# A change to a kernel

A Trainium2 kernel in raw Bass for eight cores. Each change is traced through the code before it is run; then its result is given, and at the end why.

## The inputs

From the reference program:

~~~python
D_MODEL = 1024
BATCH = 8
SEQ = 2048
DEPTH = 2
DEC_BATCH = 128
DEC_SEQ = 1
PAST_LEN = 16384
PAGE_SIZE = 128
N_EVEN = (DEPTH + 1) // 2
N_ODD = DEPTH // 2
D_POOL = D_MODEL // 2
POOL_WINDOWS = (2, 4, 8, 16)
N_POOL_GROUPS = len(POOL_WINDOWS)
POOL_GROUP = D_POOL // N_POOL_GROUPS
POOL_HIST = max(POOL_WINDOWS) - 1
D_CONV = D_MODEL // 2
CONV_WIDTH = 3
CONV_HIST = CONV_WIDTH - 1
D_IN_EVEN = D_POOL + 3 * D_CONV
D_MIX_EVEN = D_POOL + D_CONV
D_GATE = D_MODEL
CHUNK = 128
N_SG_HEADS = 8
SG_HEAD = D_GATE // N_SG_HEADS
D_FF = -(-8 * D_MODEL // (3 * 256)) * 256
EPS = 1e-6
kernel_name = "hybrid_pool_shortconv_chunkgmlp_decode_step"
def setup_inputs(seed: int = 0) -> dict:
    key = jax.random.key(seed)
    ks = jax.random.split(key, 24)
    nrm = lambda k, shape, s: jax.random.normal(k, shape, jnp.float32) * s
    return {
        "x_prompt": nrm(ks[0], (BATCH, SEQ, D_MODEL), 1.0),
        "x_sample": nrm(ks[1], (DEC_BATCH, DEC_SEQ, D_MODEL), 1.0),
        "state_pool": nrm(ks[2], (N_EVEN, DEC_BATCH, POOL_HIST, D_POOL), 1.0),
        "state_conv": nrm(ks[3], (N_EVEN, DEC_BATCH, CONV_HIST, D_CONV), 1.0),
        "norm_mix": 1.0 + nrm(ks[4], (DEPTH, D_MODEL), 0.05),
        "norm_ffn": 1.0 + nrm(ks[5], (DEPTH, D_MODEL), 0.05),
        "norm_final": 1.0 + nrm(ks[6], (D_MODEL,), 0.05),
        "w_in_even": nrm(ks[7], (N_EVEN, D_MODEL, D_IN_EVEN), D_MODEL ** -0.5),
        "w_pool": nrm(ks[8], (N_EVEN, N_POOL_GROUPS, POOL_GROUP, POOL_GROUP), POOL_GROUP ** -0.5),
        "pool_scale": 1.0 + nrm(ks[9], (N_EVEN, D_POOL), 0.1),
        "conv_w": nrm(ks[10], (N_EVEN, CONV_WIDTH, D_CONV), CONV_WIDTH ** -0.5),
        "w_out_even": nrm(ks[11], (N_EVEN, D_MIX_EVEN, D_MODEL), D_MIX_EVEN ** -0.5),
        "w_in_odd": nrm(ks[12], (N_ODD, D_MODEL, 2 * D_GATE), D_MODEL ** -0.5),
        "norm_sg": 1.0 + nrm(ks[13], (N_ODD, D_GATE), 0.05),
        "w_s": nrm(ks[14], (N_ODD, N_SG_HEADS, CHUNK, CHUNK), CHUNK ** -0.5),
        "b_s": 1.0 + nrm(ks[15], (N_ODD, N_SG_HEADS, CHUNK), 0.1),
        "w_out_odd": nrm(ks[16], (N_ODD, D_GATE, D_MODEL), D_GATE ** -0.5),
        "ffn_w_gate": nrm(ks[17], (DEPTH, D_MODEL, D_FF), D_MODEL ** -0.5),
        "ffn_w_up": nrm(ks[18], (DEPTH, D_MODEL, D_FF), D_MODEL ** -0.5),
        "ffn_w_down": nrm(ks[19], (DEPTH, D_FF, D_MODEL), D_FF ** -0.5),
    }
~~~

## The kernel

This version passes the check below. Parts that the changes do not touch are left out, as marked.

~~~python
import contextlib
import numpy as np
import concourse.bass as bass
import concourse.mybir as mybir
from concourse.bass_utils import run_bass_kernel_spmd
F32 = mybir.dt.float32
BF16 = mybir.dt.bfloat16
ALU = mybir.AluOpType
AF = mybir.ActivationFunctionType
AX = mybir.AxisListType
NCORES = 8
D = 1024
KC = 8
SEQ = 2048
NS = 16
T = SEQ + NS
DFF = 2816
NJ = DFF // 128
EPS = 1e-6
WINS = (2, 4, 8, 16)
W = 344
NT = 6
PL = W - NS
TU = ((0, 512), (512, 512), (1024, 512), (1536, 256), (1792, 272))
NB = 17
WSLOT = 4096
NWSLOT = 3
GROUPS = ((8, 8, 6), (6, 8, 8))
def prompt_width(n):
    return PL if n == NT - 1 else W
def ffn_groups(l):
    gs, j = [], 0
    for n in GROUPS[l]:
        gs.append(list(range(j, j + n)))
        j += n
    return gs
def dn_parts(chunks):
    half = (len(chunks) + 1) // 2
    return [chunks[:half], chunks[half:]]
# ... lines 40 to 47 left out
    def ffn(l):
        for g, chunks in enumerate(ffn_groups(l)):
            for jj in range(chunks[0] // 2, chunks[-1] // 2 + 1):
                plan.append((f"gu{l}_{jj}", 2 * KC * 256))
            for i, part in enumerate(dn_parts(chunks)):
                plan.append((f"dn{l}_{g}_{i}", len(part) * 1024))
# ... lines 54 to 67 left out
def _kmajor(w):
    C = w.shape[1]
    return w.reshape(KC, 128, C).transpose(1, 0, 2)
def pack_weights(inp):
    plan, offs, tot = weight_plan()
    out = np.empty((128, tot), np.float32)
    def put(name, arr):
        o, n = offs[name]
        a = np.ascontiguousarray(arr).reshape(128, -1)
        assert a.shape[1] == n, (name, a.shape, n)
        out[:, o:o + n] = a
# ... lines 79 to 89 left out
    for l in range(2):
        wg, wu, wd = inp["ffn_w_gate"][l], inp["ffn_w_up"][l], inp["ffn_w_down"][l]
        for jj in range(NJ // 2):
            g_ = _kmajor(wg[:, jj * 256:(jj + 1) * 256])
            u_ = _kmajor(wu[:, jj * 256:(jj + 1) * 256])
            put(f"gu{l}_{jj}", np.stack([g_, u_], axis=1))
        for g, chunks in enumerate(ffn_groups(l)):
            for i, part in enumerate(dn_parts(chunks)):
                r0, nch = part[0] * 128, len(part)
# ... lines 99 to 108 left out
VC_NMIX = 0
VC_NFFN = 16
VC_NFIN = 32
VC_PSCALE = 40
VC_CONVW = 44
NVEC = 56
def pack_vecs(inp):
    v = np.empty((128, NVEC), np.float32)
    def cols(a):
        return a.reshape(-1, 128).T
    v[:, VC_NMIX:VC_NMIX + 16] = cols(inp["norm_mix"].reshape(-1))
    v[:, VC_NFFN:VC_NFFN + 16] = cols(inp["norm_ffn"].reshape(-1))
    v[:, VC_NFIN:VC_NFIN + 8] = cols(inp["norm_final"])
    v[:, VC_PSCALE:VC_PSCALE + 4] = cols(inp["pool_scale"][0])
    v[:, VC_CONVW:VC_CONVW + 12] = cols(inp["conv_w"][0].reshape(-1))
    return v
class Mark:
    counted = False
    def __init__(self, sem):
        self.sem = sem
        self.value = {}
        self.n = 0
    def inc(self, *key):
        self.n += 1
        assert self.value.setdefault(key, self.n) == self.n, key
        return self.sem, 1
    def at(self, *key):
        return self.sem, self.value[key] if Mark.counted else 1
class Walk:
    def wait_ge(self, *a, **k):
        return self
    then_inc = matmul = activation = tensor_tensor = scalar_tensor_tensor = wait_ge
    tensor_scalar = tensor_reduce = tensor_copy = memset = affine_select = dma_start = wait_ge
def build_program():
    plan, offs, WTOT = weight_plan()
    nc = bass.Bass("TRN2", target_bir_lowering=False)
    def din(name, shape):
        return nc.dram_tensor(name, list(shape), F32, kind="ExternalInput").ap()
    def dout(name, shape):
        return nc.dram_tensor(name, list(shape), F32, kind="ExternalOutput").ap()
# ... lines 149 to 165 left out
    with contextlib.ExitStack() as st:
        def sb(name, n, dt, parts=128):
            return st.enter_context(nc.sbuf_tensor(name, [parts, n], dt))[:]
        def sem(name):
            return st.enter_context(nc.semaphore(name))
# ... lines 171 to 173 left out
        R1 = sb("R1", 8704, F32)
        ring = [sb(f"wring{i}", WSLOT, BF16) for i in range(NWSLOT)]
        Z = sb("Z", 3840, F32)
# ... lines 177 to 191 left out
        banks = [st.enter_context(nc.psum_tensor(f"bank{i}", [128, 512], F32))[:] for i in range(8)]
        epsc, nhalf = small[:, 33:34], small[:, 32:33]
        def xs(c, n):
            return x[:, (n * KC + c) * W:(n * KC + c + 1) * W]
        def hs(k, c0, w):
            return h[:, k * T + c0:k * T + c0 + w]
        def ms(s, c0, w):
            return mix[:, s * T + c0:s * T + c0 + w]
        def vec(i):
            return vecs[:, i:i + 1]
        P = [R1[:, g * (16 + T):(g + 1) * (16 + T)] for g in range(4)]
# ... lines 203 to 205 left out
        Zb = Z.bitcast(BF16)
# ... lines 207 to 217 left out
        sqtot = [Zb[:, 3440 + i * W:3440 + (i + 1) * W] for i in range(2)]
        gbuf = [Z[:, 2064 + i * 512:2064 + (i + 1) * 512] for i in range(2)]
        rsb = [Z[:, 3088 + i * W:3088 + (i + 1) * W] for i in range(2)]
        gv = mix[:, 1 * T:1 * T + 2048].bitcast(F32)
        vt2 = [mix[:, (2 + i) * T:(2 + i) * T + 2048].bitcast(F32) for i in range(2)]
        junk = mix[:, 0:1024]
        bsr = Z[:, 0:1024]
        vout = Z[0:16, 1024:2048]
        vN = R1.bitcast(BF16)
        SPECIAL = {"v_1": mix[:, 6 * T:6 * T + WSLOT], "u_0": mix[:, 4 * T:4 * T + WSLOT]}
# ... lines 228 to 231 left out
        load_of = {name: sum(slot_of[p] == slot_of[name] for p in ringed[:i + 1]) for i, name in enumerate(ringed)}
        def wt(name):
            if name in SPECIAL:
                return SPECIAL[name]
            return ring[slot_of[name]][:, 0:offs[name][1]]
        def landed(name):
            if name in SPECIAL:
                return s_own[name], 16
            return s_ring[slot_of[name]], 16 * load_of[name]
        s_x = [sem(f"x{n}_landed") for n in range(NT + 1)]
        s_in = {k: sem(f"{k}_landed") for k in ("vecs", "invc", "hp", "hc", "ws00", "wpool", "wsT", "gv", "bs")}
        s_store = {k: sem(f"{k}_stored") for k in ("ps", "pp", "conv", "v", "y")}
        mm = Mark(sem("product_done"))
        sqa, root, pcopy = Mark(sem("squares_by_act")), Mark(sem("root_made")), Mark(sem("p_copied"))
        conva, pooled, statea = Mark(sem("conv_by_act")), Mark(sem("pooled_scaled")), Mark(sem("states_by_act"))
        silu, gelv, gelu, pres = (Mark(sem("silu_done")), Mark(sem("v_by_act")), Mark(sem("u_gelu_done")),
                                  Mark(sem("last_x_times_gain")))
        sqv, scaled, convv, diff = (Mark(sem("squares_by_dve")), Mark(sem("h_scaled")), Mark(sem("conv_by_dve")),
                                    Mark(sem("pool_diff_done")))
        xacc, prod, vnorm, biased, gated, setv = (Mark(sem("x_added")), Mark(sem("gate_times_up")), Mark(sem("v_by_dve")),
                                                  Mark(sem("bias_added")), Mark(sem("gated")), Mark(sem("setup_by_dve")))
        sqp, psum, setp, vpow, fin = (Mark(sem("squares_by_pool")), Mark(sem("pool_sum_done")), Mark(sem("setup_by_pool")),
                                      Mark(sem("v_root_done")), Mark(sem("y_by_pool")))
        marks = (mm, sqa, root, pcopy, conva, pooled, statea, silu, gelv, gelu, pres, sqv, scaled, convv, diff,
                 xacc, prod, vnorm, biased, gated, setv, sqp, psum, setp, vpow, fin)
        FREED = {"p": (pcopy, "p"), "bx": (convv, "y"), "bc": (convv, "cc"), "bb": (convv, "bb"), "pm": (pooled, "pm"),
                 "n": (scaled, "n"), "x": (xacc, "x"), "g": (silu, "g"), "up": (prod, "up"), "v": (gelv, "v"),
                 "u": (gelu, "u"), "gm": (gated, "gm")}
        bank_of = {}
        turn = {"held": {}, "i": 0, "n": 0}
        def bank(*key):
            return banks[bank_of.get(key, 0)]
        UNITS = [(g, k) for k in range(NT) for g in (3, 2, 1, 0)]
# ... lines 265 to 277 left out
        def lag_units(it):
            return [it - 3] if it >= 3 else []
        def has_norm(stage):
            return stage in ("o0", "d0", "o1", "d1")
        def side_of(n):
            return () if n < 3 else (1, 4) if n < NT - 1 else (1, 4, 6)
        GCOL = {"s0": VC_NMIX, "o0": VC_NFFN, "d0": VC_NMIX + 8, "o1": VC_NFFN + 8}
        def tensor(E):
            turn["held"], turn["i"], turn["n"] = {}, 0, 0
            def open_bank(*key, nb=8, own=False):
                if own:
                    b = 6 + turn["n"] % 2
                    turn["n"] += 1
                else:
                    b = turn["i"] % nb
                    turn["i"] += 1
                old = turn["held"].get(b)
                if old:
                    by, what = FREED[old[0]]
                    E.wait_ge(*by.at(what, *old[1:]))
                turn["held"][b] = key
                bank_of[key] = b
                return banks[b]
            def chain(bk, w, pairs, *key):
                for i, (a, b) in enumerate(pairs):
                    ins = E.matmul(bk[:, 0:w], lhsT=a, rhs=b, start=(i == 0), stop=(i == len(pairs) - 1))
                ins.then_inc(*mm.inc(*key))
            def cols(Wt, c, stride, nk=KC):
                return [Wt[:, k * stride + c:k * stride + c + 128] for k in range(nk)]
            def ones_product(stage, n, own=True):
                bk = open_bank("n", stage, n, own=own)
                if stage == "s0":
                    E.wait_ge(*sqa.at(stage, n, 6))
                    E.wait_ge(*(sqv if n == 0 else sqp).at(stage, n, 7))
                    chain(bk, W, [(ones, s) for s in sq0], "n", stage, n)
                elif stage == "d1" and n == NT - 1:
                    E.wait_ge(*sqa.at(stage, n, 7))
                    E.wait_ge(*sqp.at(stage, n, 5))
                    i = (n * KC) % 6
                    chain(bk, W, [(ones, sqtot[n % 2]), (ones, sqone[(n * KC + 6) % 6]), (ones, sqone[(n * KC + 7) % 6])],
                          "n", stage, n)
                else:
                    E.wait_ge(*sqp.at(stage, n, 7))
                    chain(bk, W, [(ones, sqtot[n % 2])], "n", stage, n)
            def pool_product(un, nb=8):
                g, k = UNITS[un]
                bk = open_bank("pm", un, nb=nb)
                E.wait_ge(*diff.at(un))
                chain(bk, W, [(wpool[:, g * 128:(g + 1) * 128], ms(g, k * W, W))], "pm", un)
# ... lines 327 to 355 left out
            def out_proj(stage, prefix):
                left = [21, 22, 23] if stage == "o0" else []
                for n in range(NT):
                    for m in range(KC):
# ... lines 360 to 363 left out
                        if n == 0 and m % 4 == 0:
                            E.wait_ge(*landed(f"{prefix}_{m // 4}"))
                        if n == 0 and m == 0:
                            if stage == "o0":
                                E.wait_ge(*convv.at("bb", 3, NT - 1))
                                E.wait_ge(*pooled.at("pm", 20))
                            else:
                                E.wait_ge(*gated.at("gm", 7, 4))
                        if n == NT - 1 and m == 0 and stage == "o0":
                            E.wait_ge(*pooled.at("pm", 23))
                        chain(bk, W, [(l_, ms(k, n * W, W)) for k, l_ in enumerate(cols(Wt, (m % 4) * 128, 512))],
                              "x", stage, n, m)
                        if left:
                            pool_product(left.pop(0), nb=6)
            def ffn(l, before):
                late = 0
                for g, chunks in enumerate(ffn_groups(l)):
                    for jj in range(chunks[0] // 2, chunks[-1] // 2 + 1):
                        Wt = wt(f"gu{l}_{jj}")
                        for n in range(NT):
                            for ch in range(2):
                                for i, part in enumerate(("g", "up")):
                                    bk = open_bank(part, l, jj, n, ch, nb=6)
                                    if n == 0 and ch == 0 and i == 0:
                                        E.wait_ge(*landed(f"gu{l}_{jj}"))
                                    if g == 0 and jj == 0 and ch == 0 and i == 0:
                                        E.wait_ge(*scaled.at("n", before, n))
                                    chain(bk, W, [(Wt[:, i * 2048 + k * 256 + ch * 128:i * 2048 + k * 256 + ch * 128 + 128],
                                                   hs(k, n * W, W)) for k in range(KC)], part, l, jj, n, ch)
                                late += 1
                                if late == 3:
                                    ones_product(before, NT - 1)
                    tail = g == len(GROUPS[l]) - 1
                    stage = f"d{l}" if tail else f"d{l}_{g}"
                    parts = dn_parts(chunks)
                    for n in range(NT):
                        for m in range(KC):
                            if tail and n and m == (4 if l else 6):
                                ones_product(stage, n - 1)
                            bk = open_bank("x", stage, n, m, nb=6)
                            if n == 0 and m == 0:
                                E.wait_ge(*landed(f"dn{l}_{g}_0"))
                                E.wait_ge(*landed(f"dn{l}_{g}_1"))
                                E.wait_ge(*prod.at("up", l, chunks[-1] // 2, NT - 1, 1))
                            pairs = []
                            for i, part in enumerate(parts):
                                Wt = wt(f"dn{l}_{g}_{i}")
                                for o, c in enumerate(part):
                                    pairs.append((Wt[:, o * 1024 + m * 128:o * 1024 + (m + 1) * 128],
                                                  ms(c - chunks[0], n * W, W)))
                            chain(bk, W, pairs, "x", stage, n, m)
            out_proj("o0", "out0")
            ffn(0, "o0")
            for i in range(NB):
                nt = 128 if i < 16 else NS
                for hf in range(2):
                    bk = open_bank("v", i, hf, nb=6)
                    if i == 0:
                        E.wait_ge(*landed(f"v_{hf}"))
                    if i == 1 and hf == 0:
                        ones_product("d0", NT - 1)
# ... lines 425 to 457 left out
        def scalar(E):
            def squares0(n):
                if n >= 1:
                    E.wait_ge(*mm.at("n", "s0", n - 1))
                E.wait_ge(s_x[n], 16)
                for c in (0, 1, 3, 4, 6):
                    if n == 0 and c == 4:
                        E.wait_ge(s_x[NT], 16)
                    E.activation(out=sq0[c], in_=xs(c, n), func=AF.Square).then_inc(*sqa.inc("s0", n, c))
            def make_root(stage, n, to=None):
                bk = bank("n", stage, n)[:, 0:W]
                E.wait_ge(*mm.at("n", stage, n))
                E.activation(out=bk, in_=bk, func=AF.Ln, bias=epsc).then_inc(*root.inc("ln", stage, n))
                E.wait_ge(*root.at("ln", stage, n))
                E.activation(out=bk if to is None else to, in_=bk, func=AF.Exp,
                             scale=-0.5).then_inc(*root.inc("n", stage, n))
            def pool_scale(un):
                g, k = UNITS[un]
                E.wait_ge(*mm.at("pm", un))
                E.activation(out=ms(g, k * W, W), in_=bank("pm", un)[:, 0:W], func=AF.Copy,
                             scale=vec(VC_PSCALE + g)).then_inc(*pooled.inc("pm", un))
            def square(stage, n, m):
                s = n * KC + m
                if s >= 6:
                    o = s - 6
                    on, om = o // KC, o % KC
                    if stage == "d1" and on == NT - 1 and om >= 6:
                        E.wait_ge(*mm.at("n", stage, on))
                    else:
                        E.wait_ge(*sqp.at(stage, on, om if om else 1))
                E.wait_ge(*xacc.at("x", stage, n, m))
                E.activation(out=sqone[s % 6], in_=xs(m, n), func=AF.Square).then_inc(*sqa.inc(stage, n, m))
# ... lines 490 to 493 left out
            for what, a, b in first_stage():
# ... lines 495 to 503 left out
                else:
# ... lines 505 to 534 left out
                    else:
# ... lines 536 to 541 left out
                        E.activation(out=hsg[:, :, 2:3],
                                     in_=cc[:, PL + 2:PL + 18].rearrange("p (s o) -> p s o", o=1),
                                     func=AF.Copy).then_inc(*conva.inc("hc", j, n))
                    for un in lag_units(it):
                        pool_scale(un)
                    it += 1
            def x_squares(stage, hold=6):
                left = [21, 22, 23] if stage == "o0" else []
                for n in range(NT):
                    for m in range(KC):
                        if n and m == hold:
                            make_root(stage, n - 1, rsb[(n - 1) % 2] if stage == "d1" and side_of(n - 1) else None)
                        square(stage, n, m)
                        if stage == "d1" and m in side_of(n):
                            E.wait_ge(*sqa.at(stage, n, m))
                            E.activation(out=xs(m, n), in_=xs(m, n), func=AF.Copy,
                                         scale=vec(VC_NFIN + m)).then_inc(*pres.inc(n, m))
                        if left:
                            pool_scale(left.pop(0))
            def ffn(l, before):
                late = i = 0
                for g, chunks in enumerate(ffn_groups(l)):
                    for jj in range(chunks[0] // 2, chunks[-1] // 2 + 1):
                        for n in range(NT):
                            for ch in range(2):
                                if i >= 2:
                                    E.wait_ge(*prod.at(l, i - 2))
                                E.wait_ge(*mm.at("g", l, jj, n, ch))
                                E.activation(out=gbuf[i % 2][:, 0:W], in_=bank("g", l, jj, n, ch)[:, 0:W],
                                             func=AF.Silu).then_inc(*silu.inc("g", l, jj, n, ch))
                                i += 1
                                late += 1
                                if late == 3:
                                    make_root(before, NT - 1)
                x_squares(f"d{l}", 4 if l else 6)
            x_squares("o0")
            ffn(0, "o0")
            for i in range(NB):
# ... lines 580 to 585 left out
                for hf in range(2):
                    E.wait_ge(*mm.at("v", i, hf))
                    E.activation(out=vt[:, hf * 512:(hf + 1) * 512], in_=bank("v", i, hf)[0:nt, :],
                                 func=AF.Gelu).then_inc(*gelv.inc("v", i, hf))
                E.wait_ge(*gelv.at("v", i, 1))
                if i:
                    E.wait_ge(*vnorm.at("ms", i - 1))
                E.activation(out=junk[0:nt], in_=vt, func=AF.Square,
                             accum_out=ssv[0:nt, i:i + 1]).then_inc(*gelv.inc("ss", i))
# ... lines 595 to 613 left out
        def vector(E):
            def scale(stage, n, c):
                if c == 0:
                    E.wait_ge(*root.at("n", stage, n))
                ins = E.scalar_tensor_tensor(out=hs(c, n * W, W), in0=xs(c, n), scalar=vec(GCOL[stage] + c),
                                             in1=bank("n", stage, n)[:, 0:W], op0=ALU.mult, op1=ALU.mult)
                ins.then_inc(*(scaled.inc("n", stage, n) if c == KC - 1 else scaled.inc(stage, n, c)))
            def finish(n, c):
                if c in side_of(n):
                    return
                if c == 0:
                    E.wait_ge(*root.at("n", "d1", n))
                r = rsb[n % 2] if side_of(n) else bank("n", "d1", n)[:, 0:W]
                E.scalar_tensor_tensor(out=xs(c, n), in0=xs(c, n), scalar=vec(VC_NFIN + c), in1=r, op0=ALU.mult,
                                       op1=ALU.mult).then_inc(*(scaled.inc("n", "d1", n) if c == KC - 1
                                                                else scaled.inc("y", n, c)))
            def pool_diff(un):
                g, k = UNITS[un]
                wdw, c0, pw = WINS[g], k * W, prompt_width(k)
                S = prb[un % 2]
# ... lines 634 to 703 left out
            def add_x(stage, n, m):
                E.wait_ge(*mm.at("x", stage, n, m))
                E.tensor_tensor(out=xs(m, n), in0=bank("x", stage, n, m)[:, 0:W], in1=xs(m, n),
                                op=ALU.add).then_inc(*xacc.inc("x", stage, n, m))
            def x_tiles(stage, hold=6):
                todo = []
                for n in range(NT):
                    for m in range(KC):
                        if n and m == hold:
                            todo += [(n - 1, c) for c in range(KC)]
                        add_x(stage, n, m)
                        if m != hold:
                            for (t, c) in todo[:2]:
                                finish(t, c) if stage == "d1" else scale(stage, t, c)
                            del todo[:2]
                return todo
            def ffn(l, before, todo):
                late = i = 0
                for g, chunks in enumerate(ffn_groups(l)):
                    for jj in range(chunks[0] // 2, chunks[-1] // 2 + 1):
                        for n in range(NT):
                            for ch in range(2):
                                E.wait_ge(*mm.at("up", l, jj, n, ch))
                                E.wait_ge(*silu.at("g", l, jj, n, ch))
                                E.tensor_tensor(out=ms(2 * jj + ch - chunks[0], n * W, W),
                                                in0=bank("up", l, jj, n, ch)[:, 0:W], in1=gbuf[i % 2][:, 0:W],
                                                op=ALU.mult).then_inc(*prod.inc("up", l, jj, n, ch))
                                prod.value[l, i] = prod.n
                                i += 1
                                late += 1
                                for t, c in todo[:3]:
                                    scale(before, t, c)
                                del todo[:3]
                                if late == 3:
                                    todo += [(NT - 1, c) for c in range(KC)]
                    tail = g == len(GROUPS[l]) - 1
                    if tail:
                        todo = x_tiles(f"d{l}", 4 if l else 6)
                    else:
                        for n in range(NT):
                            for m in range(KC):
                                add_x(f"d{l}_{g}", n, m)
                    if l == 0 and g == 0:
                        E.wait_ge(s_in["ws00"], 16)
                        E.wait_ge(*setp.at("ident"))
                        for hh in range(8):
                            E.tensor_scalar(out=diag[:, hh * 16:(hh + 1) * 16], in0=ident16, scalar1=ws00[:, hh:hh + 1],
                                            scalar2=None, op0=ALU.mult).then_inc(*setv.inc("diag" if hh == 7 else f"diag{hh}"))
                return todo
            todo = x_tiles("o0")
# ... lines 754 to 794 left out
            todo = x_tiles("o1")
# ... lines 796 to 798 left out
        def gpsimd(E):
            def load(name):
                o, n = offs[name]
                E.dma_start(out=wt(name), in_=d_w[:, o:o + n]).then_inc(landed(name)[0], 16)
# ... lines 803 to 863 left out
            def x_sums(stage):
                for n in range(NT):
                    last = 5 if stage == "d1" and n == NT - 1 else 7
                    acc = sqacc[n % 2]
                    for m in range(1, last + 1):
                        s = n * KC + m
                        E.wait_ge(*sqa.at(stage, n, m))
                        if m > 1:
                            E.wait_ge(*sqp.at(stage, n, m - 1))
                        E.tensor_tensor(out=sqtot[n % 2] if m == last else acc, in0=sqone[(s - 1) % 6] if m == 1 else acc,
                                        in1=sqone[s % 6], op=ALU.add).then_inc(*sqp.inc(stage, n, m))
            def y_sides(n):
                for c in side_of(n):
                    E.wait_ge(*root.at("n", "d1", n))
                    E.wait_ge(*pres.at(n, c))
                    E.tensor_tensor(out=xs(c, n), in0=xs(c, n), in1=rsb[n % 2], op=ALU.mult).then_inc(*fin.inc(n, c))
            ring_ahead = ringed.index("gu0_1")
            def ring_next(*after):
                if ring_at[0] < len(ringed):
                    E.wait_ge(*mm.at(*after))
                    load(ringed[ring_at[0]])
                    ring_at[0] += 1
            ring_at = [ring_ahead]
            def ffn(l):
                for g, chunks in enumerate(ffn_groups(l)):
                    for jj in range(chunks[0] // 2, chunks[-1] // 2 + 1):
                        ring_next("up", l, jj, NT - 1, 1)
                    tail = g == len(GROUPS[l]) - 1
                    stage = f"d{l}" if tail else f"d{l}_{g}"
                    if tail:
                        x_sums(stage) if l == 0 else last_sums()
                    for i in range(2):
                        ring_next("x", stage, NT - 1, 7)
                    if l == 0 and g == 0:
                        E.dma_start(out=wsT, in_=d_wsT).then_inc(s_in["wsT"], 16)
                        E.wait_ge(s_in["wsT"], 16)
                        E.affine_select(out=wsT.rearrange("p (h t) -> p h t", h=8),
                                        in_=wsT.rearrange("p (h t) -> p h t", h=8),
                                        pattern=[[0, 8], [1, 128]], compare_op=ALU.is_ge, fill=0.0, base=0,
                                        channel_multiplier=-1).then_inc(*setp.inc("wsT"))
                    if l == 0 and g == 1:
                        load("v_1")
# ... lines 906 to 977 left out
        Mark.counted = False
# ... lines 979 to 982 left out
        Mark.counted = True
# ... lines 984 to 990 left out
_NC_CACHE = {}
def _get_program():
    if "nc" not in _NC_CACHE:
        _NC_CACHE["nc"] = build_program()
    return _NC_CACHE["nc"]
def _feat_major(a):
    n = a.shape[0]
    return a.T.reshape(KC, 128, n).transpose(1, 0, 2)
def kernel(x_prompt, x_sample, state_pool, state_conv, norm_mix, norm_ffn, norm_final,
# ... lines 1000 to 1035 left out
    R = res.results
# ... lines 1037 to 1057 left out
~~~

## The check

Each version is built for the chip and then run in the instruction-level simulator with its race detector on. The run must end, and the outputs must be finite and agree with the reference within bounds. A version can fail by a data race, a semaphore race, a deadlock, NaN or inf, wrong values, a read of memory that it has not written, or a refusal by the build. The simulator fills memory that was never written with NaN and refuses most reads of bytes that still belong to an earlier tile.

## Change 1, to the kernel above

~~~diff
--- before.py
+++ after.py
@@ -90,9 +90,8 @@
     for l in range(2):
         wg, wu, wd = inp["ffn_w_gate"][l], inp["ffn_w_up"][l], inp["ffn_w_down"][l]
         for jj in range(NJ // 2):
-            g_ = _kmajor(wg[:, jj * 256:(jj + 1) * 256])
-            u_ = _kmajor(wu[:, jj * 256:(jj + 1) * 256])
-            put(f"gu{l}_{jj}", np.stack([g_, u_], axis=1))
+            both = np.stack([_kmajor(w_[:, jj * 256:(jj + 1) * 256]) for w_ in (wg, wu)], axis=1)
+            put(f"gu{l}_{jj}", both.reshape(128, 2, KC, 2, 128).transpose(0, 1, 3, 2, 4))
         for g, chunks in enumerate(ffn_groups(l)):
             for i, part in enumerate(dn_parts(chunks)):
                 r0, nch = part[0] * 128, len(part)
@@ -218,6 +217,9 @@
         sqtot = [Zb[:, 3440 + i * W:3440 + (i + 1) * W] for i in range(2)]
         gbuf = [Z[:, 2064 + i * 512:2064 + (i + 1) * 512] for i in range(2)]
         rsb = [Z[:, 3088 + i * W:3088 + (i + 1) * W] for i in range(2)]
+        hT = R1.bitcast(BF16)[:, 0:12 * 3 * W]
+        part = [R1[:, 6192 + i * W:6192 + (i + 1) * W] for i in range(7)]
+        sumA = [Zb[:, i * 3440:i * 3440 + 3072] for i in range(2)]
         gv = mix[:, 1 * T:1 * T + 2048].bitcast(F32)
         vt2 = [mix[:, (2 + i) * T:(2 + i) * T + 2048].bitcast(F32) for i in range(2)]
         junk = mix[:, 0:1024]
@@ -238,6 +240,24 @@
             if name in SPECIAL:
                 return s_own[name], 16
             return s_ring[slot_of[name]], 16 * load_of[name]
+        def block_a(l, jj, q, i, k):
+            if q in ("A11", "A12", "S1", "A22"):
+                o = i * 2048 + ("A11", "A12", "S1", "A22").index(q) * 512 + k * 128
+                return wt(f"gu{l}_{jj}")[:, o:o + 128]
+            o = (("S2", "S3", "S4").index(q) * 2 + i) * 512 + k * 128
+            return sumA[jj % 2][:, o:o + 128]
+        def block_b(q, p, k):
+            if q in ("B11", "B21"):
+                return hs(k + 4 * (q == "B21"), 2 * p * W, W)
+            if q in ("T1", "B22"):
+                return hs(k + 4 * (q == "B22"), (2 * p + 1) * W, W)
+            o = (("T2", "T3", "T4").index(q) * 4 + k) * 3 * W + p * W
+            return hT[:, o:o + W]
+        SEVEN = {1: ("Y", "A11", "B11"), 2: ("X", "A12", "B21"), 6: ("Y", "S2", "T2"), 5: ("Z", "S1", "T1"),
+                 7: ("Y", "S3", "T3"), 4: ("Y", "A22", "T4"), 3: ("Z", "S4", "B22")}
+        def runs(l, g):
+            chunks = ffn_groups(l)[g]
+            return [(jj, p) for jj in range(max(chunks[0] // 2, 1), chunks[-1] // 2 + 1) for p in range(NT // 2)]
         s_x = [sem(f"x{n}_landed") for n in range(NT + 1)]
         s_in = {k: sem(f"{k}_landed") for k in ("vecs", "invc", "hp", "hc", "ws00", "wpool", "wsT", "gv", "bs")}
         s_store = {k: sem(f"{k}_stored") for k in ("ps", "pp", "conv", "v", "y")}
@@ -252,11 +272,15 @@
                                                   Mark(sem("bias_added")), Mark(sem("gated")), Mark(sem("setup_by_dve")))
         sqp, psum, setp, vpow, fin = (Mark(sem("squares_by_pool")), Mark(sem("pool_sum_done")), Mark(sem("setup_by_pool")),
                                       Mark(sem("v_root_done")), Mark(sem("y_by_pool")))
-        marks = (mm, sqa, root, pcopy, conva, pooled, statea, silu, gelv, gelu, pres, sqv, scaled, convv, diff,
+        snap, silus, asum, tsum, added, prodv, prodp = (
+            Mark(sem("partial_copied")), Mark(sem("silu_of_sum")), Mark(sem("weight_sums")), Mark(sem("h_sums")),
+            Mark(sem("partial_added")), Mark(sem("gate_times_up_by_dve")), Mark(sem("gate_times_up_by_pool")))
+        marks = (snap, silus, asum, tsum, added, prodv, prodp, mm, sqa, root, pcopy, conva, pooled, statea, silu, gelv, gelu, pres, sqv, scaled, convv, diff,
                  xacc, prod, vnorm, biased, gated, setv, sqp, psum, setp, vpow, fin)
         FREED = {"p": (pcopy, "p"), "bx": (convv, "y"), "bc": (convv, "cc"), "bb": (convv, "bb"), "pm": (pooled, "pm"),
                  "n": (scaled, "n"), "x": (xacc, "x"), "g": (silu, "g"), "up": (prod, "up"), "v": (gelv, "v"),
-                 "u": (gelu, "u"), "gm": (gated, "gm")}
+                 "u": (gelu, "u"), "gm": (gated, "gm"), "Yg": (silus, "21"), "Yu": (prodv, "21"),
+                 "Xg": (added, "11", 0), "Xu": (added, "11", 1), "Zg": (added, "12", 0), "Zu": (added, "12", 1)}
         bank_of = {}
         turn = {"held": {}, "i": 0, "n": 0}
         def bank(*key):
@@ -284,8 +308,10 @@
         GCOL = {"s0": VC_NMIX, "o0": VC_NFFN, "d0": VC_NMIX + 8, "o1": VC_NFFN + 8}
         def tensor(E):
             turn["held"], turn["i"], turn["n"] = {}, 0, 0
-            def open_bank(*key, nb=8, own=False):
-                if own:
+            def open_bank(*key, nb=8, own=False, at=None):
+                if at is not None:
+                    b = at
+                elif own:
                     b = 6 + turn["n"] % 2
                     turn["n"] += 1
                 else:
@@ -293,8 +319,8 @@
                     turn["i"] += 1
                 old = turn["held"].get(b)
                 if old:
-                    by, what = FREED[old[0]]
-                    E.wait_ge(*by.at(what, *old[1:]))
+                    by, *what = FREED[old[0]]
+                    E.wait_ge(*by.at(*what, *old[1:]))
                 turn["held"][b] = key
                 bank_of[key] = b
                 return banks[b]
@@ -375,24 +401,56 @@
                               "x", stage, n, m)
                         if left:
                             pool_product(left.pop(0), nb=6)
+            def seven(l, u, jj, p, which):
+                b, qa, qb = SEVEN[which]
+                for i, gu in enumerate("gu"):
+                    if which == 1:
+                        bk = open_bank("Y" + gu, l, jj, p, at=2 * (u % 2) + i)
+                    elif which == 2:
+                        bk = open_bank("X" + gu, l, jj, p, at=4 + i)
+                    elif which == 5:
+                        bk = open_bank("Z" + gu, l, jj, p, at=6 + i)
+                    else:
+                        bk = bank(b + gu, l, jj, p)
+                    if which in (6, 7, 4):
+                        E.wait_ge(*snap.at({6: "a", 7: "b", 4: "c"}[which], i, l, jj, p))
+                    if which == 3:
+                        E.wait_ge(*added.at("22", i, l, jj, p))
+                    if which == 1 and i == 0 and p == 0:
+                        E.wait_ge(*landed(f"gu{l}_{jj}"))
+                    if which == 6 and i == 0 and p == 0:
+                        E.wait_ge(*asum.at(l, jj, 4))
+                    if which == 6 and i == 0 and jj == 1:
+                        E.wait_ge(*tsum.at(l, p, 4))
+                    for k in range(4):
+                        ins = E.matmul(bk[:, 0:W], lhsT=block_a(l, jj, qa, i, k), rhs=block_b(qb, p, k),
+                                       start=(k == 0 and which in (1, 2, 5)), stop=(k == 3), skip_group_check=True)
+                    ins.then_inc(*mm.inc(which, i, l, jj, p))
             def ffn(l, before):
-                late = 0
                 for g, chunks in enumerate(ffn_groups(l)):
-                    for jj in range(chunks[0] // 2, chunks[-1] // 2 + 1):
-                        Wt = wt(f"gu{l}_{jj}")
+                    if g == 0:
+                        Wt = wt(f"gu{l}_0")
                         for n in range(NT):
                             for ch in range(2):
-                                for i, part in enumerate(("g", "up")):
-                                    bk = open_bank(part, l, jj, n, ch, nb=6)
+                                for i, gu in enumerate(("g", "up")):
+                                    bk = open_bank(gu, l, 0, n, ch, nb=6)
                                     if n == 0 and ch == 0 and i == 0:
-                                        E.wait_ge(*landed(f"gu{l}_{jj}"))
-                                    if g == 0 and jj == 0 and ch == 0 and i == 0:
+                                        E.wait_ge(*landed(f"gu{l}_0"))
+                                    if ch == 0 and i == 0:
                                         E.wait_ge(*scaled.at("n", before, n))
-                                    chain(bk, W, [(Wt[:, i * 2048 + k * 256 + ch * 128:i * 2048 + k * 256 + ch * 128 + 128],
-                                                   hs(k, n * W, W)) for k in range(KC)], part, l, jj, n, ch)
-                                late += 1
-                                if late == 3:
+                                    chain(bk, W, [(Wt[:, i * 2048 + ch * 1024 + k * 128:i * 2048 + ch * 1024 + k * 128 + 128],
+                                                   hs(k, n * W, W)) for k in range(KC)], gu, l, 0, n, ch)
+                                if (n, ch) == (1, 0):
                                     ones_product(before, NT - 1)
+                    units = runs(l, g)
+                    seven(l, 0, *units[0], 1)
+                    for u, (jj, p) in enumerate(units):
+                        for which in (2, 6, 5, 7):
+                            seven(l, u, jj, p, which)
+                        if u + 1 < len(units):
+                            seven(l, u + 1, *units[u + 1], 1)
+                        for which in (4, 3):
+                            seven(l, u, jj, p, which)
                     tail = g == len(GROUPS[l]) - 1
                     stage = f"d{l}" if tail else f"d{l}_{g}"
                     parts = dn_parts(chunks)
@@ -404,7 +462,8 @@
                             if n == 0 and m == 0:
                                 E.wait_ge(*landed(f"dn{l}_{g}_0"))
                                 E.wait_ge(*landed(f"dn{l}_{g}_1"))
-                                E.wait_ge(*prod.at("up", l, chunks[-1] // 2, NT - 1, 1))
+                                E.wait_ge(*prodv.at("12", l, *units[-1]))
+                                E.wait_ge(*prodp.at("22", l, *units[-1]))
                             pairs = []
                             for i, part in enumerate(parts):
                                 Wt = wt(f"dn{l}_{g}_{i}")
@@ -558,21 +617,50 @@
                                          scale=vec(VC_NFIN + m)).then_inc(*pres.inc(n, m))
                         if left:
                             pool_scale(left.pop(0))
+            def copy_part(name, i, l, u, units, which):
+                jj, p = units[u]
+                t = part["abc".index(name) * 2 + i]
+                if u:
+                    free = {"a": prodp.at("11", l, *units[u - 1]), "b": prodv.at("12", l, *units[u - 1]),
+                            "c": prodp.at("22", l, *units[u - 1])}[name]
+                    E.wait_ge(*free)
+                E.wait_ge(*mm.at(which, i, l, jj, p))
+                E.activation(out=t, in_=bank("Y" + "gu"[i], l, jj, p)[:, 0:W],
+                             func=AF.Copy).then_inc(*snap.inc(name, i, l, jj, p))
+            def silu_part(to, l, jj, p):
+                t = part[{"11": 0, "12": 2, "22": 4}[to]]
+                E.wait_ge(*added.at(to, 0, l, jj, p))
+                E.activation(out=t, in_=t, func=AF.Silu).then_inc(*silus.inc(to, l, jj, p))
             def ffn(l, before):
-                late = i = 0
                 for g, chunks in enumerate(ffn_groups(l)):
-                    for jj in range(chunks[0] // 2, chunks[-1] // 2 + 1):
-                        for n in range(NT):
-                            for ch in range(2):
-                                if i >= 2:
-                                    E.wait_ge(*prod.at(l, i - 2))
-                                E.wait_ge(*mm.at("g", l, jj, n, ch))
-                                E.activation(out=gbuf[i % 2][:, 0:W], in_=bank("g", l, jj, n, ch)[:, 0:W],
-                                             func=AF.Silu).then_inc(*silu.inc("g", l, jj, n, ch))
-                                i += 1
-                                late += 1
-                                if late == 3:
-                                    make_root(before, NT - 1)
+                    if g == 0:
+                        for i, (n, ch) in enumerate([(n, ch) for n in range(NT) for ch in range(2)]):
+                            if i >= 2:
+                                E.wait_ge(*prod.at("up", l, 0, *divmod(i - 2, 2)))
+                            E.wait_ge(*mm.at("g", l, 0, n, ch))
+                            E.activation(out=gbuf[i % 2][:, 0:W], in_=bank("g", l, 0, n, ch)[:, 0:W],
+                                         func=AF.Silu).then_inc(*silu.inc("g", l, 0, n, ch))
+                            if i == 2:
+                                make_root(before, NT - 1)
+                    units = runs(l, g)
+                    for i in range(2):
+                        copy_part("a", i, l, 0, units, 1)
+                    for u, (jj, p) in enumerate(units):
+                        for i in range(2):
+                            copy_part("b", i, l, u, units, 6)
+                        silu_part("11", l, jj, p)
+                        for i in range(2):
+                            copy_part("c", i, l, u, units, 7)
+                        if u + 1 < len(units):
+                            for i in range(2):
+                                copy_part("a", i, l, u + 1, units, 1)
+                        silu_part("22", l, jj, p)
+                        if u:
+                            E.wait_ge(*prodv.at("21", l, *units[u - 1]))
+                        E.wait_ge(*mm.at(4, 0, l, jj, p))
+                        E.activation(out=part[6], in_=bank("Yg", l, jj, p)[:, 0:W],
+                                     func=AF.Silu).then_inc(*silus.inc("21", l, jj, p))
+                        silu_part("12", l, jj, p)
                 x_squares(f"d{l}", 4 if l else 6)
             x_squares("o0")
             ffn(0, "o0")
@@ -717,25 +805,60 @@
                                 finish(t, c) if stage == "d1" else scale(stage, t, c)
                             del todo[:2]
                 return todo
+            def h_sums(l, p):
+                def four(k0, n):
+                    return h.rearrange("p (k t) -> p k t", k=KC)[:, k0:k0 + 4, n * W:(n + 1) * W]
+                def t_(i):
+                    return hT.rearrange("p (q k t) -> p q k t", q=3, k=4)[:, i, :, p * W:(p + 1) * W]
+                b11, b12, b21, b22 = four(0, 2 * p), four(0, 2 * p + 1), four(4, 2 * p), four(4, 2 * p + 1)
+                E.wait_ge(*scaled.at("n", "o0" if l == 0 else "o1", 2 * p + 1))
+                E.tensor_tensor(out=t_(1), in0=b22, in1=b12, op=ALU.subtract).then_inc(*tsum.inc(l, p, 3))
+                E.wait_ge(*mm.at("up", l, 0, 2 * p + 1, 1))
+                E.wait_ge(*tsum.at(l, p, 3))
+                E.tensor_tensor(out=b12, in0=b12, in1=b11, op=ALU.subtract).then_inc(*tsum.inc(l, p, 1))
+                E.wait_ge(*tsum.at(l, p, 1))
+                E.tensor_tensor(out=t_(0), in0=b22, in1=b12, op=ALU.subtract).then_inc(*tsum.inc(l, p, 2))
+                E.wait_ge(*tsum.at(l, p, 2))
+                E.tensor_tensor(out=t_(2), in0=b21, in1=t_(0), op=ALU.subtract).then_inc(*tsum.inc(l, p, 4))
+            def add_part(to, i, l, jj, p, which, copied):
+                t = part[{"11": 0, "12": 2, "22": 4}[to] + i]
+                E.wait_ge(*mm.at(which, i, l, jj, p))
+                E.wait_ge(*snap.at(copied, i, l, jj, p))
+                E.tensor_tensor(out=t, in0=bank(("X" if to == "11" else "Z") + "gu"[i], l, jj, p)[:, 0:W], in1=t,
+                                op=ALU.add).then_inc(*added.inc(to, i, l, jj, p))
             def ffn(l, before, todo):
-                late = i = 0
                 for g, chunks in enumerate(ffn_groups(l)):
-                    for jj in range(chunks[0] // 2, chunks[-1] // 2 + 1):
-                        for n in range(NT):
-                            for ch in range(2):
-                                E.wait_ge(*mm.at("up", l, jj, n, ch))
-                                E.wait_ge(*silu.at("g", l, jj, n, ch))
-                                E.tensor_tensor(out=ms(2 * jj + ch - chunks[0], n * W, W),
-                                                in0=bank("up", l, jj, n, ch)[:, 0:W], in1=gbuf[i % 2][:, 0:W],
-                                                op=ALU.mult).then_inc(*prod.inc("up", l, jj, n, ch))
-                                prod.value[l, i] = prod.n
-                                i += 1
-                                late += 1
-                                for t, c in todo[:3]:
-                                    scale(before, t, c)
-                                del todo[:3]
-                                if late == 3:
-                                    todo += [(NT - 1, c) for c in range(KC)]
+                    c0 = chunks[0]
+                    if g == 0:
+                        for i, (n, ch) in enumerate([(n, ch) for n in range(NT) for ch in range(2)]):
+                            E.wait_ge(*mm.at("up", l, 0, n, ch))
+                            E.wait_ge(*silu.at("g", l, 0, n, ch))
+                            E.tensor_tensor(out=ms(ch, n * W, W), in0=bank("up", l, 0, n, ch)[:, 0:W],
+                                            in1=gbuf[i % 2][:, 0:W], op=ALU.mult).then_inc(*prod.inc("up", l, 0, n, ch))
+                            for t, c in todo[:3]:
+                                scale(before, t, c)
+                            del todo[:3]
+                            if i == 2:
+                                todo += [(NT - 1, c) for c in range(KC)]
+                            if (n, ch) in ((3, 0), (4, 1)):
+                                h_sums(l, n // 2 - 1)
+                        h_sums(l, 2)
+                    units = runs(l, g)
+                    for u, (jj, p) in enumerate(units):
+                        for i in range(2):
+                            add_part("11", i, l, jj, p, 2, "a")
+                        for i in range(2):
+                            add_part("22", i, l, jj, p, 5, "c")
+                        E.wait_ge(*mm.at(4, 1, l, jj, p))
+                        E.wait_ge(*silus.at("21", l, jj, p))
+                        E.tensor_tensor(out=ms(2 * jj + 1 - c0, 2 * p * W, W), in0=bank("Yu", l, jj, p)[:, 0:W], in1=part[6],
+                                        op=ALU.mult).then_inc(*prodv.inc("21", l, jj, p))
+                        for i in range(2):
+                            add_part("12", i, l, jj, p, 3, "b")
+                        E.wait_ge(*silus.at("12", l, jj, p))
+                        E.wait_ge(*added.at("12", 1, l, jj, p))
+                        E.tensor_tensor(out=ms(2 * jj - c0, (2 * p + 1) * W, W), in0=part[2], in1=part[3],
+                                        op=ALU.mult).then_inc(*prodv.inc("12", l, jj, p))
                     tail = g == len(GROUPS[l]) - 1
                     if tail:
                         todo = x_tiles(f"d{l}", 4 if l else 6)
@@ -884,10 +1007,48 @@
                     load(ringed[ring_at[0]])
                     ring_at[0] += 1
             ring_at = [ring_ahead]
+            def weight_sums(l, jj, steps):
+                slot = wt(f"gu{l}_{jj}").rearrange("p (i q c) -> p i q c", i=2, q=4)
+                to = sumA[jj % 2].rearrange("p (q i c) -> p q i c", q=3, i=2)
+                a11, a12, a21, a22 = (slot[:, :, q, :] for q in range(4))
+                for step in steps:
+                    if step == 3:
+                        E.wait_ge(*landed(f"gu{l}_{jj}"))
+                        if jj >= 3:
+                            E.wait_ge(*mm.at(3, 1, l, jj - 2, NT // 2 - 1))
+                        E.tensor_tensor(out=to[:, 1], in0=a11, in1=a21, op=ALU.subtract).then_inc(*asum.inc(l, jj, 3))
+                    elif step == 1:
+                        E.wait_ge(*asum.at(l, jj, 3))
+                        E.tensor_tensor(out=a21, in0=a21, in1=a22, op=ALU.add).then_inc(*asum.inc(l, jj, 1))
+                    elif step == 2:
+                        E.wait_ge(*asum.at(l, jj, 1))
+                        E.tensor_tensor(out=to[:, 0], in0=a21, in1=a11, op=ALU.subtract).then_inc(*asum.inc(l, jj, 2))
+                    else:
+                        E.wait_ge(*asum.at(l, jj, 2))
+                        E.tensor_tensor(out=to[:, 2], in0=a12, in1=to[:, 0],
+                                        op=ALU.subtract).then_inc(*asum.inc(l, jj, 4))
+            def times(to, l, jj, p, c0):
+                i, s, n = {"11": (0, 2 * jj, 2 * p), "22": (4, 2 * jj + 1, 2 * p + 1)}[to]
+                E.wait_ge(*silus.at(to, l, jj, p))
+                E.wait_ge(*added.at(to, 1, l, jj, p))
+                E.tensor_tensor(out=ms(s - c0, n * W, W), in0=part[i], in1=part[i + 1],
+                                op=ALU.mult).then_inc(*prodp.inc(to, l, jj, p))
             def ffn(l):
                 for g, chunks in enumerate(ffn_groups(l)):
-                    for jj in range(chunks[0] // 2, chunks[-1] // 2 + 1):
-                        ring_next("up", l, jj, NT - 1, 1)
+                    c0, last = chunks[0], chunks[-1] // 2
+                    if g == 0:
+                        weight_sums(l, 1, (3, 1, 2, 4))
+                        ring_next("up", l, 0, NT - 1, 1)
+                    for jj, p in runs(l, g):
+                        times("11", l, jj, p, c0)
+                        if p == 0 and jj > max(c0 // 2, 1):
+                            ring_next(3, 1, l, jj - 1, NT // 2 - 1)
+                        if jj < last:
+                            weight_sums(l, jj + 1, ((3, 1), (2,), (4,))[p])
+                        times("22", l, jj, p, c0)
+                    ring_next(3, 1, l, last, NT // 2 - 1)
+                    if g + 1 < len(GROUPS[l]):
+                        weight_sums(l, last + 1, (3, 1, 2, 4))
                     tail = g == len(GROUPS[l]) - 1
                     stage = f"d{l}" if tail else f"d{l}_{g}"
                     if tail:
~~~

### Trace

1. The hunks in the diff's order.
   - `pack_weights`: each gu block is now (gate/up, ch, k, 128).
   - Buffers: `hT` and seven `part` tiles in R1; two `sumA` tiles in Zb.
   - Tables: `block_a`, `block_b`, `SEVEN`, `runs`.
   - Seven new marks; six FREED rows, some with an index; `open_bank` gains `at`.
   - PE: `seven`, a rewritten `ffn`, and new waits before the down products.
   - ACT: `copy_part`, `silu_part`, a rewritten `ffn`.
   - DVE: `h_sums`, `add_part`, a rewritten `ffn`.
   - Pool: `weight_sums`, `times`, and moved `ring_next` calls.

2. Packing. The strides are 2048 for gate/up, 1024 for ch and 128 for k. `block_a` uses `i * 2048 + idx * 512 + k * 128`, so idx 0..3 are ch0 k0-3 (A11), ch0 k4-7 (A12), ch1 k0-3 (A21) and ch1 k4-7 (A22). The jj=0 chain uses `ch * 1024 + k * 128`, which matches. This closes.

3. Algebra. The code gives S1=A21+A22, S2=S1-A11, S3=A11-A21, S4=A12-S2, and T1=B12-B11, T2=B22-T1, T3=B22-B12, T4=B21-T2. Y collects P1, P6, P7, P4 with copies a=P1, b=P1+P6, c=b+P7. C11=a+P2 and C22=c+P5. C21 is the final Y, where T4 carries the sign. Z becomes P5+P3 and C12=b+Z. These are the Winograd identities, so the values are right if every operand is intact.

4. PSUM. Y sits in banks 0-3 by parity of u, X in 4-5, Z in 6-7. Only products 1, 2 and 5 have start set, each opening its own bank. The Trainium skill's PSUM page says the first matmul clears the bank's bits and later ones without that flag add, so products 6, 7, 4 and 3 accumulate. Product 6 waits for copy a, 7 for b, 4 for c, and 3 for `added.at("22", i, ...)`. Does Y(u+1) reuse a live bank? It takes the other parity and waits for `silus "21"` or `prodv "21"` of u-1. X and Z wait for their additions. `by, *what` unpacks the indexed rows correctly.

5. Cycles among PE, ACT and DVE at a middle u. PE runs 2, 6, 5, 7, 1(u+1), 4, 3. ACT runs b, silu 11, c, a(u+1), silu 22, silu 21, silu 12. Copy c needs product 7, which needs b. Copy a(u+1) needs product 1(u+1), which needs only u-1's `21` results, and `prodp "11"` of u, which follows silu 11. DVE's 22 needs c and product 5; product 3 needs 22; DVE's 12 needs product 3. No cycle appears. At the last u the u+1 pieces are skipped on both PE and ACT.

6. The R1 tiles. `hT` is 12*3*344 = 12384 bf16, which is fp32 columns 0..6192. `part` covers 6192..8600, inside 8704. At u=0 of a later group `copy_part` has no free wait, but product 1 follows PE's waits on `prodv "12"` and `prodp "22"` of the previous group's last unit, so the copy's wait on mm orders it. R1 also holds P, whose state-store DMA may read it; those lines are left out, so this stays open.

7. `h_sums`. p=0 runs at (3,0) and waits for `scaled` n=1 and `up` at n=1, ch=1, so jj=0 has finished reading B12 before it is overwritten. p=1 runs at (4,1) and p=2 after the loop, each behind the corresponding waits. Later reads wait for `tsum ... 4` at jj=1. This closes.

8. The Z tiles. In bf16 elements, `sumA[1]` is 3440..6512. Among the printed neighbours are `sqtot` at 3440..4128; `gbuf[0]` from 2*2064=4128, of which 688 are used (4128..4816); `gbuf[1]` at 5152..5840; and `rsb[0]` at 6176..6864. So `sumA[1]` covers both sqtot tiles, both gbuf tiles and part of rsb[0]. The question is whether these lives are separated for jj=1, which uses `sumA[1 % 2]`.

9. Pool's first trip in `ffn(0)`: `weight_sums(l, 1, (3, 1, 2, 4))` comes before `ring_next("up", l, 0, NT - 1, 1)`. Step 3 waits for `landed("gu0_1")`; `if jj >= 3` does not apply. It then writes `to[:, 1]`, elements 4464..5488. That hits gbuf[0] at 4464..4816 and gbuf[1] at 5152..5488. Meanwhile ACT runs twelve `E.activation(out=gbuf[i % 2][:, 0:W], ...)` for jj=0 and DVE multiplies from them. Those wait only on mm, prod and silu; none names `asum`, and Pool waits on neither prod nor silu.

10. Could `landed("gu0_1")` imply that jj=0 is over? `ring_at` starts at gu0_1. If no earlier Pool call loaded it, Pool would wait for a load placed after the wait, which is a hang. The passing version decides this. With nothing loaded ahead, its jj=0..3 would load gu0_1, gu0_2, gu0_3 and only the first down block, while PE needs both before the products that release another. So gu0_1 was already loaded by the left-out lines before `ffn`, and its landing need not follow jj=0's last up product. The deadlock suspicion falls away and the ordering remains absent.

11. Can the surrounding order separate them anyway? Earlier Pool work ends around `x_sums("o0")`, whose result `sqtot[1]` PE needs for `ones_product(before, NT - 1)` after (n,ch)=(1,0). Nine of the twelve chains, and their gbuf writes, come after that point. So Pool reaches step 3 while gbuf is still in use. Step 2 then writes `to[:, 0]`, 3440..4464, over `sqtot[1]` (3784..4128), and waits only on its own asum chain rather than for the ones product that reads sqtot. Step 4 writes 5488..6512, again over gbuf[1] (5488..5840). PE's `asum.at(l, jj, 4)` wait orders the sums before product 6 but does nothing for gbuf.

12. Remaining places. For jj=3, reuse of `sumA[1]` waits for product 3 of jj=1's last unit, a sound guard. `times` uses only SBUF operands, legal for Pool. Layer 1 repeats the step 9 pattern at its own jj=1.

13. Weighing. The algebra, banks and rotation of partial sums hold. The fault is `sumA[1]` laid over gbuf and sqtot, with Pool's first sums starting during jj=0 on no wait but the weight landing. ACT and Pool write the same bytes unordered, and DVE and PE read them. Corrupted S2, S3 or gate values would follow, but the detector is expected to report the unordered accesses first. The forecast is a data race in the first ffn.

Verdict before the run: it fails with a data race (chance of passing: 4 in 100).

### Result

The version failed with a data race.

~~~text
RaceCondition: Single-core race (core 0)
WRITE(Z) without proper synchronization with prior op READ(Z) which is DVE instruction #290, but this WRITE is only synchronized with DVE instructions through #279.
Prior Instruction I-13463 : DVE TensorTensor out=[dt.bfloat16@mix_set+344:[[16512, 128], [1, 344]]] in=[dt.float32@bank5_set:[[512, 128], [1, 344]], dt.float32@Z_set+2064:[[3840, 128], [1, 344]]] op=AluOpType.mult  update:S[gate_times_up]++1
Current Instruction I-16491 :  PL TensorTensor out=[dt.bfloat16@Z_set+4464:[[7680, 128], [1, 1024]]] in=[dt.bfloat16@wring2_set:[[4096, 128], [2048, 2], [1, 512]], dt.bfloat16@wring2_set+1024:[[4096, 128], [2048, 2], [1, 512]]] op=AluOpType.subtract  update:S[weight_sums]++1
~~~

## Why change 1 failed

Another version passed the same check. Against the failing version:

~~~diff
--- before.py
+++ after.py
@@ -245,7 +245,7 @@
                 o = i * 2048 + ("A11", "A12", "S1", "A22").index(q) * 512 + k * 128
                 return wt(f"gu{l}_{jj}")[:, o:o + 128]
             o = (("S2", "S3", "S4").index(q) * 2 + i) * 512 + k * 128
-            return sumA[jj % 2][:, o:o + 128]
+            return sumA[(jj + 1) % 2][:, o:o + 128]
         def block_b(q, p, k):
             if q in ("B11", "B21"):
                 return hs(k + 4 * (q == "B21"), 2 * p * W, W)
@@ -1009,7 +1009,7 @@
             ring_at = [ring_ahead]
             def weight_sums(l, jj, steps):
                 slot = wt(f"gu{l}_{jj}").rearrange("p (i q c) -> p i q c", i=2, q=4)
-                to = sumA[jj % 2].rearrange("p (q i c) -> p q i c", q=3, i=2)
+                to = sumA[(jj + 1) % 2].rearrange("p (q i c) -> p q i c", q=3, i=2)
                 a11, a12, a21, a22 = (slot[:, :, q, :] for q in range(4))
                 for step in steps:
                     if step == 3:
@@ -1037,6 +1037,7 @@
                 for g, chunks in enumerate(ffn_groups(l)):
                     c0, last = chunks[0], chunks[-1] // 2
                     if g == 0:
+                        E.wait_ge(*sqp.at(("o0", "o1")[l], NT - 1, 7))
                         weight_sums(l, 1, (3, 1, 2, 4))
                         ring_next("up", l, 0, NT - 1, 1)
                     for jj, p in runs(l, g):
~~~

The cause is the placement of the first weight sums. `sumA[jj % 2]` sends jj=1 to `Zb[:, 3440:6512]`, and `to[:, 1]` begins at 3440+1024=4464, the message's offset. `gbuf[0]` is fp32 2064..2408, which is bf16 4128..4816. The prior read is therefore the third jj=0 multiply, n=1, ch=0, as `mix_set+344` confirms. Pool can start jj=1 while jj=0 still uses gbuf; `weight_sums` step 3 waits only for `landed(...)`. DVE is ordered only through #279, and #290 is unordered. The rule that two engines touching the same bytes, one of them writing, need synchronization is the message's, and the Trainium skill's overview agrees.

The two `(jj + 1) % 2` hunks move jj=1 to `Zb[:, 0:3072]`. `sumA[1]` then serves jj=2 first. Its step 3 follows `times("11", ...)` of jj=1, p=0, which waits on `silus` and `added`, both after the last jj=0 silu and multiply. That cures the reported race.

The added `sqp` wait holds the early write until the norm sums have finished; it likely protects the square buffers in that region, whose declarations are left out.

A chip can be harmed too: by that overview page the engines run in parallel, and unsynchronised access to the same memory is a real hazard. Not run on a chip.

The trace in hindsight. The forecast was right, and for the true cause. Step 9 decided it: `to[:, 1]` at 4464..5488 crosses `gbuf[0]` at 4464..4816 with no wait on `prod` or `silu`, the very pair reported. No step that the verdict rests on is false. Step 5 says too much in one clause: product 1 of the next unit needs more than the `21` results when that unit opens a new jj (p == 0), since it then also waits for `landed(...)`; no cycle follows from it, as the passing version keeps that wait. Steps 10 and 11 rested on left-out Pool lines: that gu0_1 was loaded early, and that Pool reaches the sums during jj=0. The message agrees with both: the Pool sum ran, so its wait on the weights had passed, and a jj=0 multiply is named as unordered before it. Step 11's second fault, the write over `sqtot[1]`, is gone in the passing version: jj=2's sums follow results of PE products issued after that ones product. Step 6's doubt about R1 is settled for the simulator, since the passing version keeps that layout.

To carry over. When a change lays a new scratch tile over existing ones, convert the neighbours to one element size and ask, for the first write of each rotating copy, which wait places it after the old tile's last reader.
